# Two-layer trunk with three parallel mixing branches, an MLP and RMS normalisation

A Trainium2 kernel in Tile, and a series of changes to it. Each change is traced through the code, then its result is given.

The kernel runs `DEPTH = 2` layers over 512 tokens of width 1024, held as tiles of 128 partitions by 512 columns. Each block of a projection is three float32r matmuls on high and low parts that ScalarE and VectorE split, and `seven` forms large products from seven block products instead of eight. `a_head` builds gated attention level by level from log-decay sums kept in `ex`, a second branch mixes tokens through `wst_t`, a third is rotary attention, and `down` adds the MLP to the rows `xr` that `finish` normalises and writes to `out`. Tiles of one tag share a fixed number of slots in a pool, and the tracked reads and writes of each tile order the engines. `high_priority`, `later` and `issue_after` only steer the order in which ready instructions are issued.

## The inputs

The reference program's inputs, by name, type and shape:

~~~text
x: float32 [1, 512, 1024]
w_in: float32 [2, 1024, 7424]
ln1: float32 [2, 1024]
lb_logits: float32 [2, 2, 512]
a_norm: float32 [2, 128]
w_s: float32 [2, 4, 128, 128]
b_s: float32 [2, 4, 128]
sink: float32 [2, 8]
w_br: float32 [2, 3, 512, 1024]
w_out: float32 [2, 1024, 1024]
ln2: float32 [2, 1024]
w_up: float32 [2, 1024, 4096]
w_down: float32 [2, 4096, 1024]
final_norm: float32 [1024]
~~~

## The kernel

This version passes the check below. Parts that the changes do not touch are left out, as marked.

~~~python
import contextlib
import math
import numpy as np
import concourse.bass as bass
from concourse import mybir
F32 = mybir.dt.float32
F32R = mybir.dt.float32r
U8 = mybir.dt.uint8
AF = mybir.ActivationFunctionType
ALU = mybir.AluOpType
P = 128
S = 512
D = 1024
KT = D // P
DEPTH = 2
NH = 4
EPS = 1e-6
CW = 1024
GA = 0.044715
GC = 0.7978845608028654
NEG = -3.0e38
LEVELS = [1, 2, 4, 8, 16, 32, 64]
A_Q, A_I, A_FF, A_FB, A_G, B_U, B_V = [i * 512 for i in range(7)]
C_Q, C_K, C_V, G_Z = 3584, 4096, 4224, 4352
def ap_of(t, off, dims):
    return bass.AP(tensor=t.tensor, offset=t.offset + off, ap=[t.ap[0]] + dims)
def _chunk_keys():
    res = []
    for l in range(DEPTH):
        res += [(l, "bu", i) for i in range(4)]
        res += [(l, "un", u, q, i) for u in range(3) for q in range(4) for i in range(2)]
        for h in range(NH):
# ... lines 33 to 42 left out
    return res
CHUNK = {k: i for i, k in enumerate(_chunk_keys())}
def trunk(tc, xT, xt, ws, vec, fnb, bsb, snk, wst, rope, cmask, amask, ident, out):
    nc = tc.nc
    ctr = [0]
    pools = []
    def pool(**kw):
        p = tc.tile_pool(**kw)
        pools.append(p)
        return p.__enter__()
    cst = pool(name="cst", bufs=1)
    sb = pool(name="sb", bufs=1)
    pad = pool(name="pad", bufs=1)
    ps = pool(name="ps", bufs=4, space=bass.MemoryType.PSUM)
    dram = pool(name="dram", bufs=1, space=bass.MemoryType.DRAM)
    SLOTS = {"x": 16, "l": 8, "l2": 4, "tv": 8, "z": 4, "rb": 1, "jk": 1,
             "xs": 16, "zt": 6,
             "yh": 8,
             "q": 2, "a": 6, "g": 2, "ch": 7,
             "yi": 16, "th": 8, "mg": 8,
             "h": 22}
    HOME = {t: p for p, ts in {"G": ("xs", "zt"), "Y1": ("yh",), "br": ("q", "a", "g", "ch"), "Y2": ("yi", "th", "mg"), "mlp": ("h",)}.items() for t in ts}
    part = {}
    BANKS = {"m": 2, "a": 2, "c": 2, "s": 2}
    GROUPS = (("m", "m", "c", "c"), ("a", "a", "s", "s"))
    WR, WB, NZ, NCT, NSM, NQ = 2, 3, 3, 4, 3, 10
    def nm(s):
        ctr[0] += 1
        return f"{s}_{ctr[0]}"
    def T(tag, name, dt=F32):
        where = part[HOME[tag]] if tag in HOME else sb
        return where.tile([P, S], dt, tag=tag, bufs=SLOTS[tag], name=nm(name))
    def begin(which):
        part[which] = pool(name=nm(which), bufs=1)
    def end(which):
        del part[which]
        pools.pop().__exit__(None, None, None)
    def Z2(name):
        return part["br"].tile([P, 2, S], F32, tag="z2", bufs=NZ, name=nm(name))
    def SM(tag, w):
        return pad.tile([P, w], F32, tag="sm_" + tag, bufs=4 if tag == "lb" else NSM, name=nm(tag))
    def CT(name):
        return part["br"].tile([P, 3 * P], F32, tag="ct", bufs=NCT, name=nm(name))
    def PT(tag, name):
        return ps.tile([P, S], F32, tag="p_" + tag, bufs=BANKS[tag], name=nm(name))
    boost = [False]
    def hp():
        return tc.high_priority() if boost[0] else contextlib.nullcontext()
    class later:
        def __init__(self, n):
            self.n = n
        def __enter__(self):
            tc.cur_priority += self.n
        def __exit__(self, *e):
            tc.cur_priority -= self.n
    cnt = [0]
    def const(src, shape, dt=F32, name=None):
        t = cst.tile(shape, dt, name=name)
        nc.sync.dma_start(t, src)
        return t
    with hp():
        vec_t = const(vec, [P, 58], name="vec_t")
    ones_t = cst.tile([P, 1], F32, name="ones_t")
    nc.vector.memset(ones_t, 1.0)
    onep_t = cst.tile([P, 1], F32, name="onep_t")
    nc.vector.memset(onep_t, 1.0)
    mhalf_t = cst.tile([P, 4], F32, name="mhalf_t")
    nc.vector.memset(mhalf_t, -0.5)
    pad_t = pad.tile([P, 40], F32, name="pad_t")
    nc.vector.memset(pad_t, 0.0)
    nc.scalar.activation(pad_t[:, 1:2], pad_t[:, 0:1], AF.Square)
    def ln_ap(which, l, kt):
        c = {"ln1": 0, "ln2": 16, "fn": 32}[which] + (l * 8 if which != "fn" else 0) + kt
        return vec_t[:, c:c + 1]
    def anorm_ap(l):
        return vec_t[:, 40 + l:41 + l]
    ready = {}
    def wload(*key):
        if key in ready:
            return ready.pop(key)
        with hp():
            raw = sb.tile([P, CW], F32, tag="wr", bufs=WR, name=nm("wr"))
            nc.sync.dma_start(raw, ws[CHUNK[key]])
            return wsplit(raw)
    def uload(*key):
        raw = []
        for i in range(10):
            t = part["wq"].tile([P, CW], F32, tag="wq", bufs=NQ, name=nm("wq"))
            if i < 8:
                with hp():
                    nc.sync.dma_start(t, ws[CHUNK[key + (i // 2, i % 2)]])
            raw.append(t)
        return [raw[2 * q:2 * q + 2] for q in range(5)]
    def whl():
        return (sb.tile([P, CW], F32R, tag="wh", bufs=WB, name=nm("wh")),
                sb.tile([P, CW], F32R, tag="wl", bufs=WB, name=nm("wl")))
    def wsplit(raw):
        hi, lo = whl()
        nc.scalar.copy(hi, raw)
        nc.vector.tensor_tensor(lo, raw, hi.bitcast(F32), ALU.subtract)
        return hi, lo
    def mm3(pt, whi, wlo, xhi, xlo, first, last):
        nc.tensor.matmul(pt, whi, xhi, start=first, stop=False)
        nc.tensor.matmul(pt, whi, xlo, start=False, stop=False)
        nc.tensor.matmul(pt, wlo, xhi, start=False, stop=last)
    def proj(xs, name, *key, bank="m"):
        return proj_w(xs, name, wload(*key), bank=bank)
    def proj_w(xs, name, w, koff=0, bank="m"):
        hi, lo = w
        pt = PT(bank, name)
        for k, x in enumerate(xs):
            c = slice((koff + k) * P, (koff + k + 1) * P)
            mm3(pt, hi[:, c], lo[:, c], x[0], x[1], k == 0, k == len(xs) - 1)
        return pt
    def proj_four(xs, name, *key):
        pts = [PT(tag, name) for tag in ("m", "m", "a", "a")]
        for i in range(4):
            hi, lo = wload(*key, i)
            for k2 in range(2):
                k = 2 * i + k2
                for f in range(4):
                    c = slice(k2 * S + f * P, k2 * S + (f + 1) * P)
                    mm3(pts[f], hi[:, c], lo[:, c], xs[k][0], xs[k][1], k == 0, k == KT - 1)
        return pts
    def proj_tok(xs, name, key, group, mid=None):
        pts = [PT(tag, name) for tag in GROUPS[group]]
        nk = len(xs)
        for i in range(nk // 2):
            if mid and i == nk // 4:
                mid()
            hi, lo = wload(*key, i)
            for k2 in range(2):
                k = 2 * i + k2
                c = slice(k2 * S, (k2 + 1) * S)
                for t in range(4):
                    tt = slice(t * P, (t + 1) * P)
                    xh, xl = xs[k][0][:, tt], xs[k][1][:, tt]
                    nc.tensor.matmul(pts[t], xh, hi[:, c], start=k == 0, stop=False)
                    nc.tensor.matmul(pts[t], xl, hi[:, c], start=False, stop=False)
                    nc.tensor.matmul(pts[t], xh, lo[:, c], start=False, stop=k == nk - 1)
        return pts
    def split(src, hi, lo, scale=None):
        if scale is None:
            nc.scalar.copy(hi, src)
            nc.vector.tensor_tensor(lo, src, hi.bitcast(F32), ALU.subtract)
        else:
            nc.scalar.activation(hi, src, AF.Copy, scale=scale)
            nc.vector.scalar_tensor_tensor(lo, src, scale, hi.bitcast(F32), ALU.mult, ALU.subtract)
    def rstd_c(pt, n):
        w = pt.shape[1]
        t = SM("ms", 4)[:, 0:w]
        nc.vector.tensor_scalar(t, pt, 1.0 / n, EPS, ALU.mult, ALU.add)
        r = SM("rs", 4)[:, 0:w]
        nc.gpsimd.tensor_tensor(r, t, mhalf_t[:, 0:w], ALU.pow)
        return r
    def rstd_d(ss, t0, w):
        t = SM("ms", 4)[:, 0:w]
        nc.vector.scalar_tensor_tensor(t, ap_of(ss, 2 * t0, [[2, w]]), EPS, ap_of(ss, 2 * t0 + 1, [[2, w]]), ALU.add, ALU.add)
        r = SM("rs", 4)[:, 0:w]
        nc.gpsimd.tensor_tensor(r, t, mhalf_t[:, 0:w], ALU.pow)
        return r
    def bcast(c):
        pt = PT("s", "bc")
        for j in range(4):
            nc.tensor.matmul(pt[:, j * P:(j + 1) * P], ap_of(c, j, [[0, P]]), id_t, start=True, stop=True)
        return pt
    class Norm:
        pass
    def norm_feat(l, xf, xrows):
        n = Norm()
        n.xs, n.xf = [], xf
        for k in range(KT):
            hi, lo = T("x", "xh", F32R), T("x", "xl", F32R)
            split(xf[k], hi, lo, ln_ap("ln1", l, k))
            n.xs.append((hi, lo))
        ss = SM("ss8", 8)
        for j, x in enumerate(xrows):
            nc.scalar.activation(T("jk", "jk"), x, AF.Square, scale=D ** -0.5, accum_out=ss[:, j:j + 1])
        for k in range(KT):
            nc.scalar.activation(xf[k], xf[k], AF.Copy, scale=ln_ap("ln1", l, k))
        with tc.high_priority():
            n.rc = rstd_d(ss, 0, 4)
        return n
    def norm_tok(which, l, xr, keep):
        n = Norm()
        n.xs, n.xf = [None] * KT, [None] * KT
        n.ss = SM("ss8", 8)
        def add(t, fl):
            j = T("jk", "jk")
            nc.scalar.activation(j, xr[t][fl], AF.Square, scale=D ** -0.5, accum_out=n.ss[:, t * 2 + fl:t * 2 + fl + 1])
        def turn(fl, ts, banks="ss"):
            w = len(ts) * P
            c0 = ts[0] * P
            for d in range(4 * fl, 4 * fl + 4):
                if n.xs[d] is None:
                    n.xs[d] = (T("x", "xh", F32R), T("x", "xl", F32R))
                    if keep:
                        n.xf[d] = T("z" if d < 4 else "l", "xf")
                pt = PT(banks[d % 2], "xT")
                for i, t in enumerate(ts):
                    nc.tensor.transpose(pt[:, i * P:(i + 1) * P], xr[t][fl][:, (d % 4) * P:(d % 4 + 1) * P], id_t)
                src = pt[:, 0:w]
                parts = [x[:, c0:c0 + w] for x in n.xs[d]]
                if keep:
                    xf = n.xf[d][:, c0:c0 + w]
                    nc.scalar.activation(xf, src, AF.Copy, scale=ln_ap(which, l, d))
                    split(xf, *parts)
                else:
                    split(src, *parts, ln_ap(which, l, d))
        def end():
            n.rc = rstd_d(n.ss, 0, 4)
        n.add, n.turn, n.end = add, turn, end
        return n
    def norm_rows(n):
        pt = bcast(n.rc)
        n.rb = T("rb", "rb")
        nc.scalar.copy(n.rb, pt)
    HT = 2 * P
    def two(pr, i):
        return tuple(x[:, i * HT:(i + 1) * HT] for x in pr)
    def left_first(new, u):
        p1 = new().rearrange("p (a b) -> p a b", a=2)
        split(u[:, 0:HT], p1[:, 0], p1[:, 1])
        sb_ = part["wq"].tile([P, 2, HT], F32, tag="sf", bufs=2, name=nm("sf"))
        nc.vector.tensor_tensor(sb_[:, 0], u[:, 0:HT], u[:, HT:], ALU.subtract)
        return {1: (p1[:, 0], p1[:, 1]), "u": u, "s": sb_}
    def left_second(new, h, v):
        V = nc.vector
        u, sb_ = h.pop("u"), h.pop("s")
        v_ = (new(), new())
        split(v, *v_)
        h.update({2: two(v_, 0), 4: two(v_, 1)})
        left_sums(new, h, u, v, sb_)
        return h
    def left_sums(new, h, u, v, sb_=None):
        V = nc.vector
        a11, a21, a12, a22 = u[:, 0:HT], u[:, HT:], v[:, 0:HT], v[:, HT:]
        if sb_ is None:
            sb_ = part["wq"].tile([P, 2, HT], F32, tag="sf", bufs=2, name=nm("sf"))
            V.tensor_tensor(sb_[:, 0], a11, a21, ALU.subtract)
        sa = part["wq"].tile([P, 2, HT], F32, tag="sf", bufs=2, name=nm("sf"))
# ... lines 284 to 290 left out
        h.update({5: two(a_, 0), 6: two(a_, 1), 7: two(b_, 0), 3: two(b_, 1)})
    def behind(mark):
        return tc.issue_after(mark.ins) if mark else contextlib.nullcontext()
    def left_x(n, mark=None):
        res = []
        for k in range(4):
            h = {1: two(n.xs[k], 0), 2: two(n.xs[k + 4], 0), 4: two(n.xs[k + 4], 1)}
            with behind(mark if k == 3 else None):
                left_sums(lambda: T("xs", "xs", F32R), h, n.xf[k], n.xf[k + 4])
            res.append(h)
        return res
    def early_sums(raw, mark=None):
        b11, b12, b22, b21, t1 = raw
        for i in range(2):
            nc.vector.tensor_tensor(t1[i], b11[i], b12[i], ALU.add)
        with behind(mark):
            for i in range(2):
                nc.vector.tensor_tensor(b12[i], b12[i], b22[i], ALU.add)
    def seven(raw, hs, name, on, order=(1, 2, 6, 7, 5, 4, 3), between=None, apart=False, mark=None):
        b11, t3, b22, b21, t1 = raw
        V = nc.vector
        banks = {}
        use = {1: ("c", b11, "P1"), 2: ("m", b21, "P2"), 6: ("c", b11, "P16"), 7: ("a", t3, "P7"),
               5: ("c", t1, "P165"), 4: ("a", b21, "P74"), 3: ("c", b22, "P1653")}
        def mms(pt, p, k, xh, xl, hi, lo, c, start):
            t = slice(p * P, (p + 1) * P)
            nc.tensor.matmul(pt, xh[:, t], hi[:, c], start=start and k == 0, stop=False, skip_group_check=True)
            nc.tensor.matmul(pt, xl[:, t], hi[:, c], start=False, stop=False, skip_group_check=True)
            nc.tensor.matmul(pt, xh[:, t], lo[:, c], start=False, stop=k == 3, skip_group_check=True)
        for n in order:
            tag, w, which = use[n]
            start = n in (1, 2, 7)
            if start:
                banks[tag] = [PT(tag, name + {"c": "A", "m": "B", "a": "C"}[tag]) for _ in range(2)]
            pts = banks[tag]
            with hp(), behind(mark):
                for i in range(2):
                    if n == 6:
                        V.tensor_tensor(b11[i], t1[i], b22[i], ALU.add)
                    elif n == 4:
                        V.tensor_tensor(b21[i], b21[i], b11[i], ALU.add)
            split_w = []
            for s_ in range(2):
                with hp():
                    split_w.append(wsplit(w[s_]))
                if not apart or n != order[-1]:
                    for k2 in range(2):
                        c = slice(k2 * S, (k2 + 1) * S)
                        for p in range(2):
                            mms(pts[p], p, 2 * s_ + k2, *hs[2 * s_ + k2][n], *split_w[s_], c, start)
            for p in range(2):
                if apart and n == order[-1]:
                    for k in range(4):
                        c = slice((k % 2) * S, (k % 2 + 1) * S)
                        mms(pts[p], p, k, *hs[k][n], *split_w[k // 2], c, start)
                with hp():
                    on(which, p, pts[p])
            if n == order[0] and between:
                between()
    def down(qd, raw, hs, acc, xr, r2, nr2, done, last):
        V = nc.vector
# ... lines 352 to 364 left out
        if qd == 3:
            for fl in range(2):
                for t in range(4):
                    V.scalar_tensor_tensor(xr[t][fl], acc[t][fl], r2[:, t:t + 1], xr[t][fl], ALU.mult, ALU.add)
        seven(raw, hs, "d", on, apart=last and qd == 3)
    def lower_bounds():
        a, b = vec_t[:, 42:50], vec_t[:, 50:58]
        V = nc.vector
        m = T("a", "lbm")[:, 0:8]
        V.tensor_tensor(m, a, b, ALU.max)
        ea, eb = SM("lb", 8), SM("lb", 8)
        V.tensor_tensor(ea, a, m, ALU.subtract)
        V.tensor_tensor(eb, b, m, ALU.subtract)
        nc.scalar.activation(ea, ea, AF.Exp)
        nc.scalar.activation(eb, eb, AF.Exp)
        s = SM("lb", 8)
        V.tensor_tensor(s, ea, eb, ALU.add)
        V.reciprocal(s, s)
        V.tensor_tensor(ea, ea, s, ALU.mult)
        V.tensor_tensor(eb, eb, s, ALU.mult)
        lb = SM("lb", 8)
        V.tensor_tensor(lb, ea, eb, ALU.add)
        V.tensor_tensor(lb, lb, ea, ALU.subtract)
        om = SM("lb", 8)
        V.tensor_scalar(om, lb, -1.0, 1.0, ALU.mult, ALU.add)
        res = []
        for i, src in enumerate((om, lb)):
            g, z = SM("lb", 8), SM("lb", 8)
            V.tensor_scalar(z, src, 0.0, -1.0e30, ALU.is_le, ALU.mult)
            V.tensor_scalar(g, src, 1e-38, None, ALU.max)
            nc.scalar.activation(g, g, AF.Ln)
            r = cst.tile([P, 8], F32, name=f"lbr{i}")
            V.tensor_tensor(r, g, z, ALU.add)
            res.append(r)
        dl = cst.tile([P, 8], F32, name="lbd")
        V.tensor_tensor(dl, res[0], res[1], ALU.subtract)
        return res[0], res[1], dl
    def a_gates(l, h, z2, lbs):
        ex = part["br"].tile([P, 4, S], F32, tag="ex", bufs=1, name=nm("ex"))
        lfo = [ex[:, 3], ex[:, 1]]
        e = Z2("ga")
        nc.scalar.activation(e, z2, AF.Abs)
        nc.scalar.activation(e, e, AF.Exp, scale=-1.0)
        nc.scalar.activation(e, e, AF.Ln, bias=onep_t[:, 0:1])
        if l == 0:
            for d in range(2):
                nc.vector.scalar_tensor_tensor(lfo[d], z2[:, d], 0.0, e[:, d], ALU.min, ALU.subtract)
                nc.vector.tensor_tensor(ex[:, 2 * d], lfo[d], z2[:, d], ALU.subtract)
        else:
            l1p, llb, dl = lbs
            u = e
            nc.vector.scalar_tensor_tensor(u, z2, 0.0, e, ALU.min, ALU.subtract)
            for d in range(2):
                c = slice(d * 4 + h, d * 4 + h + 1)
                nc.vector.scalar_tensor_tensor(ex[:, 2 * d], u[:, d], l1p[:, c], z2[:, d], ALU.add, ALU.subtract)
                nc.scalar.activation(z2[:, d], u[:, d], AF.Abs, bias=dl[:, c])
                nc.vector.tensor_scalar(u[:, d], u[:, d], l1p[:, c], llb[:, c], ALU.add, ALU.max)
            nc.scalar.activation(z2, z2, AF.Exp, scale=-1.0)
            nc.scalar.activation(z2, z2, AF.Ln, bias=onep_t[:, 0:1])
            for d in range(2):
                nc.vector.tensor_tensor(lfo[d], u[:, d], z2[:, d], ALU.add)
        return ex
    def a_head(l, h, ex, q, vt):
        H = P // 2
        at = part["br"].tile([P, 4, P], F32, tag="at", bufs=1, name=nm("at"))
        own = part["br"].tile([P, 4, H], F32, tag="own", bufs=1, name=nm("own"))
        def attn(pt, c, kk, qq, other=False):
            for st in range(4):
                for h_ in range(2):
                    k0 = st * P + h_ * H
                    q0 = st * P + (1 - h_ if other else h_) * H
                    nc.tensor.matmul(pt[h_ * H:(h_ + 1) * H, c * S // 2 + st * H:c * S // 2 + (st + 1) * H], kk[:, k0:k0 + H], qq[:, q0:q0 + H], start=True, stop=True, skip_group_check=True)
        def half(pt, c):
            return pt[:, c * 4 * H:(c + 1) * 4 * H].rearrange("p (a b) -> p a b", a=4)
        def put(pt, c, mi):
            nc.vector.copy_predicated(own, ap_of(amask_t, mi * H, [[0, 4], [1, H]]), half(pt, c))
        X, R, Y, PP = 0, S, 2 * S, 3 * S
        def factors(L):
            nb = 256 // L
            shp = "p (b h i) -> p b h i"
            e_k = ap_of(ex, 0, [[2 * L, nb], [2 * S + L, 2], [1, L]])
            e_q = ap_of(ex, S, [[2 * L, nb], [2 * S + L, 2], [1, L]])
            qt = T("a", "qt")
            nc.scalar.activation(qt.rearrange(shp, b=nb, h=2), e_q, AF.Exp)
            nc.vector.tensor_tensor(qt, qt, q, ALU.mult)
            kt_ = T("a", "kt")
            nc.scalar.activation(kt_.rearrange(shp, b=nb, h=2), e_k, AF.Exp)
            return kt_, qt
        def sums(L):
            nb = 256 // L
            d = [[2 * L, nb], [1, L]]
            z = [[2 * L, nb], [0, L]]
            for o_, ostep, i_, istep in ((X, PP + L - X, PP + 2 * L - 1, -L), (Y + L, R - Y - L, R, L)):
                o_ap = ap_of(ex, o_, [[ostep, 2]] + d)
                nc.vector.tensor_tensor(o_ap, o_ap, ap_of(ex, i_, [[istep, 2]] + z), ALU.add)
        one = factors(1)
        key = Z2("key")
        nc.scalar.activation(key, ap_of(ex, 0, [[2 * S, 2], [1, S]]), AF.Exp)
        nc.vector.tensor_tensor(key[:, 0], key[:, 0], key[:, 1], ALU.add)
        sums(1)
        pt = PT("a", "at")
        attn(pt, 1, key[:, 0], q)
        attn(pt, 0, *one)
        nc.scalar.copy(own, half(pt, 0))
        put(pt, 1, 0)
        for li in (1, 3, 5):
            fs = []
            for L in LEVELS[li:li + 2]:
                fs.append(factors(L))
                sums(L)
            pt = PT("a", "at")
            attn(pt, 1, *fs[1], li == 5)
            attn(pt, 0, *fs[0])
            put(pt, 0, li)
            if li < 5:
                put(pt, 1, li + 1)
        for h_ in range(2):
            r = slice(h_ * H, (h_ + 1) * H)
            nc.scalar.copy(at[r, :, (1 - h_) * H:(2 - h_) * H], half(pt, 1)[r])
            nc.scalar.copy(at[r, :, h_ * H:(h_ + 1) * H], own[r])
        W3 = 3 * P
        dec = SM("ms", 4)
        nc.scalar.activation(dec[:, 0:2], ap_of(ex, PP + 2 * P - 1, [[P, 2]]), AF.Exp)
        nc.scalar.activation(dec[:, 2:4], ap_of(ex, R + P, [[P, 2]]), AF.Exp)
        sts, qds = [], []
        for dr, (ko, qo) in enumerate(((0, P), (P, 0))):
            kd = T("a", "kd")[:, 0:W3]
            nc.scalar.activation(kd, ex[:, 2 * dr, ko:ko + W3], AF.Exp)
            pt = PT("a", "kT")
            for i in range(3):
                nc.tensor.transpose(pt[:, i * P:(i + 1) * P], kd[:, i * P:(i + 1) * P], id_t)
            kT = part["br"].tile([P, W3], F32, tag="kT", bufs=1, name=nm("kT"))
            nc.scalar.copy(kT, pt[:, 0:W3])
            ps_ = PT("a", "stp")
            for i in range(3):
                nc.tensor.matmul(ps_[:, i * P:(i + 1) * P], kT[:, i * P:(i + 1) * P], vt[ko // P + i][:, h * P:(h + 1) * P], start=True, stop=True)
            st_ = part["br"].tile([P, 3, P], F32, tag="st", bufs=2, name=nm("st"))
            order = (0, 1, 2) if dr == 0 else (2, 1, 0)
# ... lines 503 to 506 left out
            qd = T("a", "qd")[:, 0:W3]
            nc.scalar.activation(qd, ex[:, 3 - 2 * dr, qo:qo + W3], AF.Exp)
            nc.vector.tensor_tensor(qd, qd, q[:, qo:qo + W3], ALU.mult)
            sts.append(st_)
            qds.append(qd)
        po = PT("a", "av")
        for tt in range(4):
            c = slice(tt * P, (tt + 1) * P)
            parts = [(at[:, tt], vt[tt][:, h * P:(h + 1) * P])]
            if tt > 0:
                parts.append((qds[0][:, (tt - 1) * P:tt * P], sts[0][:, tt - 1]))
            if tt < 3:
                parts.append((qds[1][:, c], sts[1][:, tt]))
            for i, (w_, m_) in enumerate(parts):
                nc.tensor.matmul(po[:, c], w_, m_, start=i == 0, stop=i == len(parts) - 1)
        sq = T("a", "asq")
        ss = SM("ss", 4)
        for tt in range(4):
            c = slice(tt * P, (tt + 1) * P)
            nc.scalar.activation(sq[:, c], po[:, c], AF.Square, accum_out=ss[:, tt:tt + 1])
        rc = rstd_c(ss, P)
        o = T("a", "ao")
        nc.vector.tensor_tensor(o.rearrange("p (a b) -> p a b", a=4), po.rearrange("p (a b) -> p a b", a=4), ap_of(rc, 0, [[1, 4], [0, P]]), ALU.mult)
        pt = PT("a", "oT")
        for tt in range(4):
            c = slice(tt * P, (tt + 1) * P)
            nc.tensor.transpose(pt[:, c], o[:, c], id_t)
        on = T("l", "on")
        nc.scalar.activation(on, pt, AF.Copy, scale=anorm_ap(l))
        return on
    begin("wq")
    begin("G")
    x0, x0r = [], []
    def x_load(k):
        t = T("l", "x")
        with hp():
            nc.sync.dma_start(t, xT[:, k])
        x0.append(t)
    x_load(0)
    raw, hi, lo = sb.tile([P, CW], F32, tag="wr", bufs=WR, name=nm("wr")), *whl()
# ... lines 547 to 566 left out
    xspill = dram.tile([P, 4, D], F32, name="xspill")
    thd = dram.tile([P, 8, D], F32, name="thd")
    mgd = dram.tile([P, KT, S], F32, name="mgd")
    mcd = dram.tile([P, 8, S], F32, name="mcd")
    for l in range(DEPTH):
        xs = n1.xs
        def evac(pt, tag, name):
            t = T(tag, name)
            with hp():
                nc.vector.tensor_tensor(t, pt, n1.rb, ALU.mult)
            return t
        def a_ffb(h):
            z2 = Z2("z2")
            for d in range(2):
                pt = proj(xs, f'f{h}', l, 'f', h, d)
                with hp():
                    nc.vector.tensor_tensor(z2[:, d], pt, n1.rb, ALU.mult)
            return a_gates(l, h, z2, lbs)
        def gelu2(z):
            sq = T("jk", "gs")
            nc.scalar.activation(sq, z, AF.Square, scale=math.sqrt(GA))
            nc.vector.scalar_tensor_tensor(sq, sq, 1.0, z, ALU.add, ALU.mult)
            nc.scalar.activation(sq, sq, AF.Tanh, scale=GC)
            nc.vector.scalar_tensor_tensor(z, sq, 1.0, z, ALU.add, ALU.mult)
            return z
        def project_bu():
            pts = proj_four(xs, "bu", l, "bu")
            norm_rows(n1)
            return [evac(pt, "l2", "bu") for pt in pts]
        bu = []
        if l == 0:
            bu = project_bu()
        rc = n1.rc
        sc = SM("gsc", 12)
        with tc.high_priority():
            nc.vector.tensor_scalar(sc[:, 0:4], rc, 0.5, None, ALU.mult)
            nc.vector.tensor_scalar(sc[:, 4:8], rc, -0.5, None, ALU.mult)
            mark = nc.vector.tensor_scalar(sc[:, 8:12], rc, -1.0, None, ALU.mult)
        hx = left_x(n1, mark if l == 0 else None)
        if l == 0:
            raw = uload(l, "un", 0)
            early_sums(raw, mark)
            boost[0] = True
        vt = [None] * 4
        bv = [None] * 4
        def on_tok(which, p, pt):
            A, V = nc.scalar, nc.vector
            lo_, hi_ = slice(p, p + 1), slice(2 + p, 3 + p)
            if which == "P1":
                vt[p] = T("tv", "vt")
                A.activation(vt[p], pt, AF.Copy, scale=rc[:, lo_])
            elif which == "P2":
                V.scalar_tensor_tensor(vt[p], pt, rc[:, lo_], vt[p], ALU.mult, ALU.add)
            elif which == "P16":
                vt[2 + p] = T("tv", "vt")
                A.activation(vt[2 + p], pt, AF.Copy, scale=rc[:, hi_])
            elif which == "P7":
                bv[2 + p] = T("tv", "bv")
                A.activation(bv[2 + p], pt, AF.Copy, scale=sc[:, 10 + p:11 + p])
            elif which == "P165":
                V.scalar_tensor_tensor(bv[2 + p], pt, sc[:, 10 + p:11 + p], bv[2 + p], ALU.mult, ALU.add)
            elif which == "P74":
                V.scalar_tensor_tensor(vt[2 + p], pt, rc[:, hi_], vt[2 + p], ALU.mult, ALU.add)
            else:
                bv[p] = T("tv", "bv")
                A.activation(bv[p], pt, AF.Copy, scale=sc[:, 8 + p:9 + p])
        def on_gate(i):
            w = {}
            def keep(z, t, fl):
                nc.gpsimd.dma_start(thd[:, i * 4 + t, fl * S:(fl + 1) * S], z)
            def on(which, p, pt):
                A, V = nc.scalar, nc.vector
                if which in ("P1", "P16", "P7"):
                    w[which, p] = T("zt", "zt")
                    A.copy(w[which, p], pt)
                elif which == "P1653":
                    z = T("zt", "zt")
                    A.activation(z, pt, AF.Tanh, scale=sc[:, 4 + p:5 + p])
                    keep(z, p, 1)
                else:
                    z = w.pop(({"P2": "P1", "P165": "P7", "P74": "P16"}[which], p))
                    V.tensor_tensor(z, z, pt, ALU.add)
                    t, fl, c = {"P2": (p, 0, p), "P165": (2 + p, 1, 6 + p), "P74": (2 + p, 0, 2 + p)}[which]
                    A.activation(z, z, AF.Tanh, scale=sc[:, c:c + 1])
                    keep(z, t, fl)
            return on
        for u in range(3):
            nxt = uload(l, "un", u + 1) if u < 2 else None
            if u == 0:
                seven(raw, hx, "t", on_tok, (1, 7, 6, 2, 5, 4, 3), (lambda: bu.extend(project_bu())) if l else None, mark=None if l else mark)
            else:
                seven(raw, hx, "g", on_gate(u - 1))
            if nxt:
                early_sums(nxt)
            raw = nxt
        end("G")
        end("wq")
        begin("Y1")
        begin("br")
        if l == 0:
            amask_t = cst.tile([P, 6 * 64], U8, name="amask_t")
            am = T("a", "am")
            nc.sync.dma_start(am[:, 0:384], amask)
            nc.vector.tensor_copy(amask_t, am[:, 0:384])
            snk_t = const(bass.AP(tensor=snk.tensor, offset=snk.offset, ap=[[0, P], [1, 16]]), [P, 16], name="snk_t")
        cmask_t = part["br"].tile([P, 3 * P], F32, tag="cmask", bufs=1, name=nm("cmask"))
        nc.gpsimd.dma_start(cmask_t, cmask)
        wst_t, bsb_t, cos_t, sin_t = (T("l", n) for n in ("wst", "bsb", "cos", "sin"))
        nc.gpsimd.dma_start(wst_t, wst[l])
        nc.gpsimd.dma_start(bsb_t, bass.AP(tensor=bsb.tensor, offset=bsb.offset + l * 512, ap=[[0, P], [1, 512]]))
        nc.gpsimd.dma_start(cos_t, rope[:, 0])
        nc.gpsimd.dma_start(sin_t, rope[:, 1])
        oa = []
        g0 = a_ffb(0)
        q0 = evac(proj(xs, "q", l, "q", 0), "q", "q")
        oa.append(a_head(l, 0, g0, q0, vt))
        if l == 0:
            lbs = lower_bounds()
        for i in range(4):
            gelu2(bu[i])
        for t in range(4):
            v = gelu2(bv[t])
            st = SM("bn", 6)
            nc.vector.bn_stats(st, v)
            mv = SM("mv", 2)
            nc.vector.bn_aggr(mv, st)
            rs = SM("lr", 1)
            nc.vector.tensor_scalar(rs, mv[:, 1:2], 4 * EPS, None, ALU.add)
            nc.gpsimd.tensor_tensor(rs, rs, mhalf_t[:, 0:1], ALU.pow)
            nc.vector.tensor_scalar(v, v, mv[:, 0:1], rs[:, 0:1], ALU.subtract, ALU.mult)
        yb = []
        for g in range(4):
            pt = PT("s", "mx")
            for n in range(4):
                nc.tensor.matmul(pt[:, n * P:(n + 1) * P], bv[n][:, g * P:(g + 1) * P], wst_t[:, g * P:(g + 1) * P], start=True, stop=True)
            y = T("g", "yb")
            bb = ap_of(bsb_t, g * P, [[0, 4], [1, P]])
            nc.vector.tensor_tensor(y.rearrange("p (a b) -> p a b", a=4), pt.rearrange("p (a b) -> p a b", a=4), bb, ALU.add)
            nc.vector.scalar_tensor_tensor(bu[g], y, 0.5, bu[g], ALU.mult, ALU.mult)
            yb.append(bu[g])
        def y_split(ys, tag):
            res = []
            for y in ys:
                hi, lo = T(tag, "yh", F32R), T(tag, "yl", F32R)
                split(y, hi, lo)
                res.append((hi, lo))
            return res
        ys = y_split(yb, "yh")
        wbr = [None]
        def merge_b(d):
            z = evac(proj(xs, "gz", l, "gz", d), "z", "gz")
            with hp():
                nc.scalar.activation(z, z, AF.Tanh, scale=0.5)
            if d % 2 == 0:
                wbr[0] = wload(l, "yb", d // 2)
            yp = proj_w(ys, "yB", wbr[0], (d % 2) * 4)
            m = T("g", "mg")
            with hp():
                nc.vector.scalar_tensor_tensor(m, z, 1.0, yp, ALU.add, ALU.mult)
            nc.gpsimd.dma_start(mgd[:, d], m)
        sg = []
        def gate_a():
            z = evac(proj(xs, "ag", l, "ag", len(sg)), "l2", "ag")
            th = T("jk", "th")
            nc.scalar.activation(th, z, AF.Tanh, scale=0.5)
            nc.vector.scalar_tensor_tensor(z, th, 1.0, z, ALU.add, ALU.mult)
            sg.append(z)
        def rot(z):
            sh = T("g", "sh")
            nc.vector.stream_shuffle(sh, z, list(range(8, 16)) + list(range(8)) + list(range(16, 32)))
            nc.vector.tensor_tensor(sh, sh, sin_t, ALU.mult)
            nc.vector.tensor_tensor(z, z, cos_t, ALU.mult)
            nc.vector.tensor_tensor(z, z, sh, ALU.add)
            return z
# ... lines 741 to 757 left out
        def c_q(j):
            z = rot(cq[j])
            qs = [T("ch", "q2", F32R), T("ch", "q2", F32R)]
            for h, (r, o) in enumerate(((lo64, hi64), (hi64, lo64))):
                nc.scalar.copy(qs[h][r], z[r])
                nc.vector.tensor_tensor(qs[h][o], z[r], qs[h][r].bitcast(F32), ALU.subtract)
            return qs
# ... lines 765 to 794 left out
        def c_out(j, n, lo_, nb, Ps):
            if n == 0:
                yc.append(T("l", "yc"))
            pT = part["br"].tile([P, 3, 2, P], F32, tag="pT", bufs=1, name=nm("pT"))
# ... lines 799 to 810 left out
        def gates(tag, i, fl):
            res = []
            for t in range(4):
                z = T(tag, "th")
                nc.gpsimd.dma_start(z, thd[:, i * 4 + t, fl * S:(fl + 1) * S])
                res.append(z)
            return res
        def fill(*ds):
            with later(30000):
                for d in ds:
                    merge_b(d)
        def c_run(j):
            nonlocal prev
            with later(15000):
                qs = c_q(j)
                for n in range(4):
                    cur = c_scores(j, n, qs)
                    if prev is not None:
                        c_out(*prev)
                    prev = cur
        def head(h):
            g = a_ffb(h)
            q = evac(proj(xs, "q", l, "q", h), "q", "q")
            oa.append(a_head(l, h, g, q, vt))
# ... lines 835 to 867 left out
        def turn_sum(fl):
            for d in range(4 * fl, 4 * fl + 4):
                pt = PT("s" if fl else "c", "mT")
                for t in range(4):
                    nc.tensor.transpose(pt[:, t * P:(t + 1) * P], mcs[fl][t][:, (d % 4) * P:(d % 4 + 1) * P], id_t)
                hi, lo = T("yi", "mgh", F32R), T("yi", "mgl", F32R)
                m = T("th", "mB")
                nc.gpsimd.dma_start(m, mgd[:, d])
                with hp():
                    nc.vector.tensor_tensor(m, m, pt, ALU.add)
                    split(m, hi, lo)
                ms[d] = (hi, lo)
# ... lines 880 to 922 left out
        def finish(ts):
            n = len(ts)
            rc = rstd_d(n1.ss, ts[0], n)
            for i, t in enumerate(ts):
                e = int(t > 1)
                nc.scalar.activation(xr[t][e], xr[t][e], AF.Copy, scale=rc[:, i:i + 1])
                nc.vector.scalar_tensor_tensor(xr[t][1 - e], xr[t][1 - e], rc[:, i:i + 1], fn_t[1 - e], ALU.mult, ALU.mult)
                for fl in range(2):
                    q = nc.gpsimd if t > 1 else nc.sync if fl else nc.scalar
                    q.dma_start(out[:, t, fl * S:(fl + 1) * S], xr[t][fl])
# ... lines 933 to 947 left out
            def new():
                nh[0] += 1
                return T("jk" if nh[0] == 1 else "rb" if nh[0] > 27 else "l2" if nh[0] > 23 else "h", "sh", F32R)
# ... lines 951 to 985 left out
    def tproj(w, cols):
        return w[:, cols].reshape(KT, P, P).transpose(1, 0, 2).reshape(P, CW)
    def rows(w, r, cols):
        return w[r:r + 2 * P, cols].reshape(2, P, S).transpose(1, 0, 2).reshape(P, CW)
    def col(base, i):
        return np.arange(base + i * P, base + (i + 1) * P)
# ... lines 992 to 1067 left out
_NAMES = ["xT", "xt", "ws", "vec", "fnb", "bsb", "snk", "wst", "rope", "cmask", "amask", "ident"]
def kernel(**inputs):
# ... lines 1070 to 1075 left out
    for name in _NAMES:
        v = np.ascontiguousarray(host[name])
        arrays[f"in_{name}_dram"] = v
        args.append(nc.dram_tensor(f"in_{name}_dram", v.shape, mybir.dt.from_np(v.dtype), kind="ExternalInput").ap())
    args.append(nc.dram_tensor("out_0_dram", (P, 4, D), F32, kind="ExternalOutput").ap())
# ... lines 1081 to 1086 left out
~~~

## The check

Each version is built for the chip and then run in the instruction-level simulator with its race detector on. The run must end, and the outputs must be finite and agree with the reference within bounds. A version can fail by a data race (a PSUM bank conflict among them), a semaphore race, a deadlock, NaN or inf, wrong values, a read of memory that it has not written, or a refusal by the build. The simulator fills memory that was never written with NaN and refuses most reads of bytes that still belong to an earlier tile. Tile gives a tile its slot at its first write; tiles of one tag take their slots in the order in which the code first writes them, while other ready work may be reordered; a deadlock over slots is found when the kernel is built.

## Change 1, to the kernel above

~~~diff
--- before.py
+++ after.py
@@ -58,7 +58,7 @@
     SLOTS = {"x": 16, "l": 8, "l2": 4, "tv": 8, "z": 4, "rb": 1, "jk": 1,
              "xs": 16, "zt": 6,
              "yh": 8,
-             "q": 2, "a": 6, "g": 2, "ch": 7,
+             "q": 2, "a": 3, "g": 2, "ch": 10,
              "yi": 16, "th": 8, "mg": 8,
              "h": 22}
     HOME = {t: p for p, ts in {"G": ("xs", "zt"), "Y1": ("yh",), "br": ("q", "a", "g", "ch"), "Y2": ("yi", "th", "mg"), "mlp": ("h",)}.items() for t in ts}
@@ -250,7 +250,9 @@
                 else:
                     split(src, *parts, ln_ap(which, l, d))
         def end():
-            n.rc = rstd_d(n.ss, 0, 4)
+            s = SM("s4", 4)
+            nc.vector.tensor_tensor(s, ap_of(n.ss, 0, [[2, 4]]), ap_of(n.ss, 1, [[2, 4]]), ALU.add)
+            n.rc = rstd_c(s, D)
         n.add, n.turn, n.end = add, turn, end
         return n
     def norm_rows(n):
@@ -428,18 +430,18 @@
         H = P // 2
         at = part["br"].tile([P, 4, P], F32, tag="at", bufs=1, name=nm("at"))
         own = part["br"].tile([P, 4, H], F32, tag="own", bufs=1, name=nm("own"))
-        def attn(pt, c, kk, qq, other=False):
+        def attn(kk, qq, other=False):
+            pt = PT("a", "at")
             for st in range(4):
                 for h_ in range(2):
                     k0 = st * P + h_ * H
                     q0 = st * P + (1 - h_ if other else h_) * H
-                    nc.tensor.matmul(pt[h_ * H:(h_ + 1) * H, c * S // 2 + st * H:c * S // 2 + (st + 1) * H], kk[:, k0:k0 + H], qq[:, q0:q0 + H], start=True, stop=True, skip_group_check=True)
-        def half(pt, c):
-            return pt[:, c * 4 * H:(c + 1) * 4 * H].rearrange("p (a b) -> p a b", a=4)
-        def put(pt, c, mi):
-            nc.vector.copy_predicated(own, ap_of(amask_t, mi * H, [[0, 4], [1, H]]), half(pt, c))
+                    nc.tensor.matmul(pt[h_ * H:(h_ + 1) * H, st * H:(st + 1) * H], kk[:, k0:k0 + H], qq[:, q0:q0 + H], start=True, stop=True, skip_group_check=True)
+            return pt[:, 0:4 * H].rearrange("p (a b) -> p a b", a=4)
+        def put(pt, mi):
+            nc.vector.copy_predicated(own, ap_of(amask_t, mi * H, [[0, 4], [1, H]]), pt)
         X, R, Y, PP = 0, S, 2 * S, 3 * S
-        def factors(L):
+        for li, L in enumerate(LEVELS):
             nb = 256 // L
             shp = "p (b h i) -> p b h i"
             e_k = ap_of(ex, 0, [[2 * L, nb], [2 * S + L, 2], [1, L]])
@@ -449,39 +451,27 @@
             nc.vector.tensor_tensor(qt, qt, q, ALU.mult)
             kt_ = T("a", "kt")
             nc.scalar.activation(kt_.rearrange(shp, b=nb, h=2), e_k, AF.Exp)
-            return kt_, qt
-        def sums(L):
-            nb = 256 // L
+            if L == 1:
+                pt = attn(kt_, qt)
+                nc.scalar.copy(own, pt)
+                key = Z2("key")
+                nc.scalar.activation(key, ap_of(ex, 0, [[2 * S, 2], [1, S]]), AF.Exp)
+                nc.vector.tensor_tensor(key[:, 0], key[:, 0], key[:, 1], ALU.add)
+                pt = attn(key[:, 0], q)
+                put(pt, 0)
+            elif L < H:
+                put(attn(kt_, qt), li)
+            else:
+                pt = attn(kt_, qt, True)
+                for h_ in range(2):
+                    r = slice(h_ * H, (h_ + 1) * H)
+                    nc.scalar.copy(at[r, :, (1 - h_) * H:(2 - h_) * H], pt[r])
+                    nc.scalar.copy(at[r, :, h_ * H:(h_ + 1) * H], own[r])
             d = [[2 * L, nb], [1, L]]
             z = [[2 * L, nb], [0, L]]
             for o_, ostep, i_, istep in ((X, PP + L - X, PP + 2 * L - 1, -L), (Y + L, R - Y - L, R, L)):
                 o_ap = ap_of(ex, o_, [[ostep, 2]] + d)
                 nc.vector.tensor_tensor(o_ap, o_ap, ap_of(ex, i_, [[istep, 2]] + z), ALU.add)
-        one = factors(1)
-        key = Z2("key")
-        nc.scalar.activation(key, ap_of(ex, 0, [[2 * S, 2], [1, S]]), AF.Exp)
-        nc.vector.tensor_tensor(key[:, 0], key[:, 0], key[:, 1], ALU.add)
-        sums(1)
-        pt = PT("a", "at")
-        attn(pt, 1, key[:, 0], q)
-        attn(pt, 0, *one)
-        nc.scalar.copy(own, half(pt, 0))
-        put(pt, 1, 0)
-        for li in (1, 3, 5):
-            fs = []
-            for L in LEVELS[li:li + 2]:
-                fs.append(factors(L))
-                sums(L)
-            pt = PT("a", "at")
-            attn(pt, 1, *fs[1], li == 5)
-            attn(pt, 0, *fs[0])
-            put(pt, 0, li)
-            if li < 5:
-                put(pt, 1, li + 1)
-        for h_ in range(2):
-            r = slice(h_ * H, (h_ + 1) * H)
-            nc.scalar.copy(at[r, :, (1 - h_) * H:(2 - h_) * H], half(pt, 1)[r])
-            nc.scalar.copy(at[r, :, h_ * H:(h_ + 1) * H], own[r])
         W3 = 3 * P
         dec = SM("ms", 4)
         nc.scalar.activation(dec[:, 0:2], ap_of(ex, PP + 2 * P - 1, [[P, 2]]), AF.Exp)
~~~

The change gives each level of `a_head` its own PSUM tile, sets "a" to three slots and "ch" to ten, and computes `n.rc` in `end` of `norm_tok` through `rstd_c`. Two things are to be checked: whether the tiles of tag "a" in `a_head` never need more than three slots at once, and whether `norm_tok` divides the squares by `D` exactly once between `add` and `n.rc`.

In each level `a_head` writes `qt`, then `kt_`, and the level's `attn` reads both before the next `T("a", "qt")`. `key` comes from `Z2` and takes no "a" slot. Later the first `qd` stays alive while the second pass adds `kd` and `qd`; the first `kd` is finished after its three transposes. That makes three, and `asq` and `ao` follow the matmuls that read both `qd`. Three slots are enough.

In `add`, `scale=D ** -0.5` puts a factor 1/1024 into every square, so a row's two sums already add up to its mean square. `end` adds the pair into `s` and calls `rstd_c(s, D)`, which multiplies by `1.0 / n`, another 1/1024. For a mean square of 1 the `pow` sees about 0.00098, and `n.rc` is about 32 times too large.

`turn` with `keep` fills the `n.xf` that `left_x` reads, so such a norm serves as `n1`. Its `rc` enters `n.rb` and `sc`, and the tanh and exp gates saturate. `finish` takes `n1.ss` directly, yet normalises rows already wrong, and `out` receives wrong finite values.

Verdict: it gives wrong values.

Result: the version gave wrong values.

~~~text
output 0 (1, 512, 1024): relative error 8.350e-01 (under 2e-2 is asked for); farthest at (0, 381, 20): -1.5365948677062988 for 2.6190268993377686
~~~

## Change 2, to the kernel above

~~~diff
--- before.py
+++ after.py
@@ -65,7 +65,7 @@
     part = {}
     BANKS = {"m": 2, "a": 2, "c": 2, "s": 2}
     GROUPS = (("m", "m", "c", "c"), ("a", "a", "s", "s"))
-    WR, WB, NZ, NCT, NSM, NQ = 2, 3, 3, 4, 3, 10
+    WR, WB, NZ, NCT, NSM, NQ = 2, 3, 2, 4, 3, 10
     def nm(s):
         ctr[0] += 1
         return f"{s}_{ctr[0]}"
~~~

The change lowers `NZ` from three to two, so that the tiles of tag "z2" in the "br" pool share two slots. Two things are to be checked: whether `z2`, `e` and `key` never have to be held three at a time, and whether each wait for a "z2" slot ends without needing an instruction that itself waits behind that tile's first write.

The printed calls of `Z2` follow one order per head: `z2` in `a_ffb`, `e` in `a_gates`, `key` in `a_head`. `z2` and `e` are live together. In layer 0 their last reads fill `ex`; in layer 1, where `u = e`, the last read is `nc.vector.tensor_tensor(lfo[d], u[:, d], z2[:, d], ALU.add)`. `key` is computed from `ex`, after all of those lines. The demand is two tiles, then one, so two slots hold them.

`key` waits for a read inside `a_gates`, and no line there touches `key`. In the next head `z2` takes the slot beside `key`, and `e` waits for `attn(pt, 1, key[:, 0], q)`. That matmul needs its own head's `key` and `q` and a PSUM slot of tag "a", all written earlier in the code than the new `e`.

The single `ex` buffer adds no circle. The next head's `ex` waits for the earlier head's factors, sums and `qd`, but the earlier `key` received its slot before the new `z2`, because slots of one tag go out in write order. Every wait points backwards.

Verdict: it passes the check.

Result: the version passed the check.

## Change 3, to the kernel above

~~~diff
--- before.py
+++ after.py
@@ -58,7 +58,7 @@
     SLOTS = {"x": 16, "l": 8, "l2": 4, "tv": 8, "z": 4, "rb": 1, "jk": 1,
              "xs": 16, "zt": 6,
              "yh": 8,
-             "q": 2, "a": 6, "g": 2, "ch": 7,
+             "q": 2, "a": 3, "g": 2, "ch": 10,
              "yi": 16, "th": 8, "mg": 8,
              "h": 22}
     HOME = {t: p for p, ts in {"G": ("xs", "zt"), "Y1": ("yh",), "br": ("q", "a", "g", "ch"), "Y2": ("yi", "th", "mg"), "mlp": ("h",)}.items() for t in ts}
@@ -217,11 +217,13 @@
             n.xs.append((hi, lo))
         ss = SM("ss8", 8)
         for j, x in enumerate(xrows):
-            nc.scalar.activation(T("jk", "jk"), x, AF.Square, scale=D ** -0.5, accum_out=ss[:, j:j + 1])
+            nc.scalar.activation(T("jk", "jk"), x, AF.Square, accum_out=ss[:, j:j + 1])
         for k in range(KT):
             nc.scalar.activation(xf[k], xf[k], AF.Copy, scale=ln_ap("ln1", l, k))
+        s = SM("s4", 4)
         with tc.high_priority():
-            n.rc = rstd_d(ss, 0, 4)
+            nc.vector.tensor_tensor(s, ap_of(ss, 0, [[2, 4]]), ap_of(ss, 1, [[2, 4]]), ALU.add)
+            n.rc = rstd_c(s, D)
         return n
     def norm_tok(which, l, xr, keep):
         n = Norm()
@@ -229,7 +231,7 @@
         n.ss = SM("ss8", 8)
         def add(t, fl):
             j = T("jk", "jk")
-            nc.scalar.activation(j, xr[t][fl], AF.Square, scale=D ** -0.5, accum_out=n.ss[:, t * 2 + fl:t * 2 + fl + 1])
+            nc.scalar.activation(j, xr[t][fl], AF.Square, accum_out=n.ss[:, t * 2 + fl:t * 2 + fl + 1])
         def turn(fl, ts, banks="ss"):
             w = len(ts) * P
             c0 = ts[0] * P
@@ -428,18 +430,18 @@
         H = P // 2
         at = part["br"].tile([P, 4, P], F32, tag="at", bufs=1, name=nm("at"))
         own = part["br"].tile([P, 4, H], F32, tag="own", bufs=1, name=nm("own"))
-        def attn(pt, c, kk, qq, other=False):
+        def attn(kk, qq, other=False):
+            pt = PT("a", "at")
             for st in range(4):
                 for h_ in range(2):
                     k0 = st * P + h_ * H
                     q0 = st * P + (1 - h_ if other else h_) * H
-                    nc.tensor.matmul(pt[h_ * H:(h_ + 1) * H, c * S // 2 + st * H:c * S // 2 + (st + 1) * H], kk[:, k0:k0 + H], qq[:, q0:q0 + H], start=True, stop=True, skip_group_check=True)
-        def half(pt, c):
-            return pt[:, c * 4 * H:(c + 1) * 4 * H].rearrange("p (a b) -> p a b", a=4)
-        def put(pt, c, mi):
-            nc.vector.copy_predicated(own, ap_of(amask_t, mi * H, [[0, 4], [1, H]]), half(pt, c))
+                    nc.tensor.matmul(pt[h_ * H:(h_ + 1) * H, st * H:(st + 1) * H], kk[:, k0:k0 + H], qq[:, q0:q0 + H], start=True, stop=True, skip_group_check=True)
+            return pt[:, 0:4 * H].rearrange("p (a b) -> p a b", a=4)
+        def put(pt, mi):
+            nc.vector.copy_predicated(own, ap_of(amask_t, mi * H, [[0, 4], [1, H]]), pt)
         X, R, Y, PP = 0, S, 2 * S, 3 * S
-        def factors(L):
+        for li, L in enumerate(LEVELS):
             nb = 256 // L
             shp = "p (b h i) -> p b h i"
             e_k = ap_of(ex, 0, [[2 * L, nb], [2 * S + L, 2], [1, L]])
@@ -449,39 +451,27 @@
             nc.vector.tensor_tensor(qt, qt, q, ALU.mult)
             kt_ = T("a", "kt")
             nc.scalar.activation(kt_.rearrange(shp, b=nb, h=2), e_k, AF.Exp)
-            return kt_, qt
-        def sums(L):
-            nb = 256 // L
+            if L == 1:
+                pt = attn(kt_, qt)
+                nc.scalar.copy(own, pt)
+                key = Z2("key")
+                nc.scalar.activation(key, ap_of(ex, 0, [[2 * S, 2], [1, S]]), AF.Exp)
+                nc.vector.tensor_tensor(key[:, 0], key[:, 0], key[:, 1], ALU.add)
+                pt = attn(key[:, 0], q)
+                put(pt, 0)
+            elif L < H:
+                put(attn(kt_, qt), li)
+            else:
+                pt = attn(kt_, qt, True)
+                for h_ in range(2):
+                    r = slice(h_ * H, (h_ + 1) * H)
+                    nc.scalar.copy(at[r, :, (1 - h_) * H:(2 - h_) * H], pt[r])
+                    nc.scalar.copy(at[r, :, h_ * H:(h_ + 1) * H], own[r])
             d = [[2 * L, nb], [1, L]]
             z = [[2 * L, nb], [0, L]]
             for o_, ostep, i_, istep in ((X, PP + L - X, PP + 2 * L - 1, -L), (Y + L, R - Y - L, R, L)):
                 o_ap = ap_of(ex, o_, [[ostep, 2]] + d)
                 nc.vector.tensor_tensor(o_ap, o_ap, ap_of(ex, i_, [[istep, 2]] + z), ALU.add)
-        one = factors(1)
-        key = Z2("key")
-        nc.scalar.activation(key, ap_of(ex, 0, [[2 * S, 2], [1, S]]), AF.Exp)
-        nc.vector.tensor_tensor(key[:, 0], key[:, 0], key[:, 1], ALU.add)
-        sums(1)
-        pt = PT("a", "at")
-        attn(pt, 1, key[:, 0], q)
-        attn(pt, 0, *one)
-        nc.scalar.copy(own, half(pt, 0))
-        put(pt, 1, 0)
-        for li in (1, 3, 5):
-            fs = []
-            for L in LEVELS[li:li + 2]:
-                fs.append(factors(L))
-                sums(L)
-            pt = PT("a", "at")
-            attn(pt, 1, *fs[1], li == 5)
-            attn(pt, 0, *fs[0])
-            put(pt, 0, li)
-            if li < 5:
-                put(pt, 1, li + 1)
-        for h_ in range(2):
-            r = slice(h_ * H, (h_ + 1) * H)
-            nc.scalar.copy(at[r, :, (1 - h_) * H:(2 - h_) * H], half(pt, 1)[r])
-            nc.scalar.copy(at[r, :, h_ * H:(h_ + 1) * H], own[r])
         W3 = 3 * P
         dec = SM("ms", 4)
         nc.scalar.activation(dec[:, 0:2], ap_of(ex, PP + 2 * P - 1, [[P, 2]]), AF.Exp)
~~~

The change gives each level of `a_head` its own PSUM tile, resizes "a" and "ch", drops the `D ** -0.5` scale from the squares, and moves `norm_feat` to `rstd_c`. Two things are to be checked: whether every reader of the sums from `norm_feat` and `add`, `end` and `finish` included, divides by `D` exactly once, and whether three "a" slots hold all live tiles of `a_head`.

`norm_feat` now squares without a scale, adds the two half-row sums into `s`, and `rstd_c(s, D)` multiplies by `1.0 / n`, so that path divides by 1024 once. `add` also lost its `scale=D ** -0.5`, but `end` still calls `rstd_d(n.ss, 0, 4)`. The line in `rstd_d` uses `EPS` with `ALU.add, ALU.add`: it adds the two sums and `EPS` and divides by nothing. `finish` calls `rstd_d(n1.ss, ts[0], n)` on the same kind of sums. Both of these readers therefore divide zero times. For a mean square of 1 the `pow` sees 1024, and the factor is 1/32 instead of 1.

For the slots, `qt` and `kt_` of a level are read by its `attn` before the next level. The peak comes with the first `qd`, the second `kd` and the second `qd`, which is three, so the slots suffice.

The sums decide. In `finish` both halves of `xr[t]` are multiplied by `rc` and sent to `out`, so the output is scaled about 32 times too small, on top of layer norms that `end` shrank by the same factor.

Verdict: it gives wrong values.

Result: the version gave wrong values.

~~~text
output 0 (1, 512, 1024): relative error 9.837e-01 (under 2e-2 is asked for); farthest at (0, 470, 225): 0.04227611795067787 for 4.552748203277588
~~~

## Change 4, to the kernel above

~~~diff
--- before.py
+++ after.py
@@ -58,7 +58,7 @@
     SLOTS = {"x": 16, "l": 8, "l2": 4, "tv": 8, "z": 4, "rb": 1, "jk": 1,
              "xs": 16, "zt": 6,
              "yh": 8,
-             "q": 2, "a": 6, "g": 2, "ch": 7,
+             "q": 2, "a": 3, "g": 2, "ch": 10,
              "yi": 16, "th": 8, "mg": 8,
              "h": 22}
     HOME = {t: p for p, ts in {"G": ("xs", "zt"), "Y1": ("yh",), "br": ("q", "a", "g", "ch"), "Y2": ("yi", "th", "mg"), "mlp": ("h",)}.items() for t in ts}
@@ -428,18 +428,18 @@
         H = P // 2
         at = part["br"].tile([P, 4, P], F32, tag="at", bufs=1, name=nm("at"))
         own = part["br"].tile([P, 4, H], F32, tag="own", bufs=1, name=nm("own"))
-        def attn(pt, c, kk, qq, other=False):
+        def attn(kk, qq, other=False):
+            pt = PT("a", "at")
             for st in range(4):
                 for h_ in range(2):
                     k0 = st * P + h_ * H
                     q0 = st * P + (1 - h_ if other else h_) * H
-                    nc.tensor.matmul(pt[h_ * H:(h_ + 1) * H, c * S // 2 + st * H:c * S // 2 + (st + 1) * H], kk[:, k0:k0 + H], qq[:, q0:q0 + H], start=True, stop=True, skip_group_check=True)
-        def half(pt, c):
-            return pt[:, c * 4 * H:(c + 1) * 4 * H].rearrange("p (a b) -> p a b", a=4)
-        def put(pt, c, mi):
-            nc.vector.copy_predicated(own, ap_of(amask_t, mi * H, [[0, 4], [1, H]]), half(pt, c))
+                    nc.tensor.matmul(pt[h_ * H:(h_ + 1) * H, st * H:(st + 1) * H], kk[:, k0:k0 + H], qq[:, q0:q0 + H], start=True, stop=True, skip_group_check=True)
+            return pt[:, 0:4 * H].rearrange("p (a b) -> p a b", a=4)
+        def put(pt, mi):
+            nc.vector.copy_predicated(own, ap_of(amask_t, mi * H, [[0, 4], [1, H]]), pt)
         X, R, Y, PP = 0, S, 2 * S, 3 * S
-        def factors(L):
+        for li, L in enumerate(LEVELS):
             nb = 256 // L
             shp = "p (b h i) -> p b h i"
             e_k = ap_of(ex, 0, [[2 * L, nb], [2 * S + L, 2], [1, L]])
@@ -449,39 +449,27 @@
             nc.vector.tensor_tensor(qt, qt, q, ALU.mult)
             kt_ = T("a", "kt")
             nc.scalar.activation(kt_.rearrange(shp, b=nb, h=2), e_k, AF.Exp)
-            return kt_, qt
-        def sums(L):
-            nb = 256 // L
+            if L == 1:
+                pt = attn(kt_, qt)
+                nc.scalar.copy(own, pt)
+                key = Z2("key")
+                nc.scalar.activation(key, ap_of(ex, 0, [[2 * S, 2], [1, S]]), AF.Exp)
+                nc.vector.tensor_tensor(key[:, 0], key[:, 0], key[:, 1], ALU.add)
+                pt = attn(key[:, 0], q)
+                put(pt, 0)
+            elif L < H:
+                put(attn(kt_, qt), li)
+            else:
+                pt = attn(kt_, qt, True)
+                for h_ in range(2):
+                    r = slice(h_ * H, (h_ + 1) * H)
+                    nc.scalar.copy(at[r, :, (1 - h_) * H:(2 - h_) * H], pt[r])
+                    nc.scalar.copy(at[r, :, h_ * H:(h_ + 1) * H], own[r])
             d = [[2 * L, nb], [1, L]]
             z = [[2 * L, nb], [0, L]]
             for o_, ostep, i_, istep in ((X, PP + L - X, PP + 2 * L - 1, -L), (Y + L, R - Y - L, R, L)):
                 o_ap = ap_of(ex, o_, [[ostep, 2]] + d)
                 nc.vector.tensor_tensor(o_ap, o_ap, ap_of(ex, i_, [[istep, 2]] + z), ALU.add)
-        one = factors(1)
-        key = Z2("key")
-        nc.scalar.activation(key, ap_of(ex, 0, [[2 * S, 2], [1, S]]), AF.Exp)
-        nc.vector.tensor_tensor(key[:, 0], key[:, 0], key[:, 1], ALU.add)
-        sums(1)
-        pt = PT("a", "at")
-        attn(pt, 1, key[:, 0], q)
-        attn(pt, 0, *one)
-        nc.scalar.copy(own, half(pt, 0))
-        put(pt, 1, 0)
-        for li in (1, 3, 5):
-            fs = []
-            for L in LEVELS[li:li + 2]:
-                fs.append(factors(L))
-                sums(L)
-            pt = PT("a", "at")
-            attn(pt, 1, *fs[1], li == 5)
-            attn(pt, 0, *fs[0])
-            put(pt, 0, li)
-            if li < 5:
-                put(pt, 1, li + 1)
-        for h_ in range(2):
-            r = slice(h_ * H, (h_ + 1) * H)
-            nc.scalar.copy(at[r, :, (1 - h_) * H:(2 - h_) * H], half(pt, 1)[r])
-            nc.scalar.copy(at[r, :, h_ * H:(h_ + 1) * H], own[r])
         W3 = 3 * P
         dec = SM("ms", 4)
         nc.scalar.activation(dec[:, 0:2], ap_of(ex, PP + 2 * P - 1, [[P, 2]]), AF.Exp)
~~~

The change rewrites the levels of `a_head` as one loop with a PSUM tile for each `attn` call, and sets "a" to three slots and "ch" to ten. Two things are to be checked: whether `qt`, `kt_`, `kd` and `qd` never need more than three "a" slots at once, and whether each level's factors and `key` read `ex` before that level's sums overwrite it.

Each level writes `qt` and `kt_`, and its eight `attn` matmuls read both before the next level's `qt` in code order. The next `qt` may take the third slot; the next `kt_` waits for a slot that those matmuls release. After the levels, `kd` ends with its three transposes, the first `qd` stays, and the second `kd` and `qd` bring the count to three. `asq` and `ao` follow the last reads of all of them. Three slots hold.

The lines that add into `o_ap` stand last in the loop body. `e_q` and `e_k` are read at its top, and `key` is computed from `ex` inside `if L == 1`, so the tracked overlap on `ex` puts every read before that level's overwrite. `dec` and `kd` come after the sums of level 64.

`li` 1 to 5 and the 0 for `key` match the six 64-column masks. Each `attn` fills columns 0 to 255 of its own tile, every element once. The Trainium skill, page "PSUM — Partial Sum Buffer", says a group's first matmul clears status bits and not data, so earlier blocks survive.

Verdict: it passes the check.

Result: the version passed the check.

## Change 5, on top of change 4

~~~diff
--- before.py
+++ after.py
@@ -58,7 +58,7 @@
     SLOTS = {"x": 16, "l": 8, "l2": 4, "tv": 8, "z": 4, "rb": 1, "jk": 1,
              "xs": 16, "zt": 6,
              "yh": 8,
-             "q": 2, "a": 3, "g": 2, "ch": 10,
+             "q": 2, "a": 6, "g": 2, "ch": 7,
              "yi": 16, "th": 8, "mg": 8,
              "h": 22}
     HOME = {t: p for p, ts in {"G": ("xs", "zt"), "Y1": ("yh",), "br": ("q", "a", "g", "ch"), "Y2": ("yi", "th", "mg"), "mlp": ("h",)}.items() for t in ts}
~~~

The change sets the slots of tag "a" from three to six and those of tag "ch" from ten to seven, and leaves the code that uses them as it is. Two things are to be checked: whether seven slots cover the "ch" tiles that are live together in the order of their first writes, and whether the "br" pool with the new counts fits the SBUF space available to it.

`c_q` writes two "ch" tiles for each `j`, and `c_run` hands them to `c_scores(j, n, qs)` for `n` from 0 to 3 before a later `c_run` writes its own pair. The kernel above, which passes the check, runs these same lines with `"ch": 7`. Apart from the slot counts, the version this change starts from rewrote only lines of `a_head`, and none of them calls `T` with tag "ch". The set of "ch" tiles, their first-write order and their readers are thus those that seven slots already serve. `a_head` cannot hold them up through its own slots: its levels use two "a" tiles at a time and its tail three, against six slots now.

Both tags have tiles of `[P, S]`, 512 columns of 4 bytes, since `hi.bitcast(F32)` keeps the shape of an `F32R` tile. One tile is 2 KiB per partition. Three plus ten is 13 tiles, or 26 KiB; six plus seven is again 13 tiles, or 26 KiB. Both tags belong to "br" through `HOME`, so the demand of that pool does not grow, and the space that held it still does.

Verdict: it passes the check.

Result: the version passed the check.

## Change 6, on top of change 4

~~~diff
--- before.py
+++ after.py
@@ -641,7 +641,7 @@
         for u in range(3):
             nxt = uload(l, "un", u + 1) if u < 2 else None
             if u == 0:
-                seven(raw, hx, "t", on_tok, (1, 7, 6, 2, 5, 4, 3), (lambda: bu.extend(project_bu())) if l else None, mark=None if l else mark)
+                seven(raw, hx, "t", on_tok, (1, 7, 6, 2, 5, 4, 3), (lambda: bu.extend(project_bu())) if l else None)
             else:
                 seven(raw, hx, "g", on_gate(u - 1))
             if nxt:
~~~

The change stops passing `mark` to the first call of `seven` in layer 0, so its sums no longer carry an ordering edge behind that instruction. Two things are to be checked: whether the sums into `b11` and `b21` stay ordered after the reads and writes they depend on, and whether high-priority work of `seven` can be placed ahead of `mark` without a cycle of waits over slots.

With `mark` left at `None`, `behind` gives a null context. The order is (1, 7, 6, 2, 5, 4, 3). `b11` is read by `early_sums` into `t1` and by `wsplit` for product 1 before product 6 overwrites it with `t1[i]` plus `b22[i]`. `b21` is split for product 2 before product 4 adds the new `b11` to it. These are reads and writes of the same tiles, so tracking makes each sum wait for them. The dropped edge was only an issue order behind `mark`.

The two sums write in place into "wq" tiles whose slots are already held, so running early takes no slot. `mark` itself needs `rc` and `sc`. `sc` has had its slot since `sc[:, 0:4]` was written, and `rc` comes from the squares and `rstd_d`, which use no PSUM, "wh" or "wl" tile.

`on_tok` reads columns 8 to 11 of `sc`, which `mark` writes, so the PSUM banks of products 7, 5 and 3 stay held until `mark` is done. Nothing `mark` waits for lies behind those banks, and no circle exists.

Verdict: it passes the check.

Result: the version passed the check.
